# Reordering the expert step on the tensor and scalar engines: hidden-state transposes, gathers for the next step, the slot table and the first down projection

A Trainium2 kernel in raw Bass, reviewed for correctness before it was run.

## The reference

~~~python
import jax, jax.numpy as jnp
from jax import lax
import numpy as np
D_MODEL = 1024
BATCH = 1
SEQ = 256
DEPTH = 1
DEC_BATCH = 1
DEC_SEQ = 64
PAST_LEN = 256
CHUNK = 64
A_HEADS = 8
A_HEAD_DIM = 64
A_WIDTH = A_HEADS * A_HEAD_DIM
A_PAST_CHUNKS = 8
A_BAND = (A_PAST_CHUNKS + 1) * CHUNK
A_MAX_REL = 256
MLP_CHUNK = 128
MLP_GROUPS = 8
MLP_WIDTH = 512
MLP_GROUP_DIM = MLP_WIDTH // MLP_GROUPS
N_IN = 3 * A_WIDTH + 2 * MLP_WIDTH + 2 * D_MODEL
SPLIT_POINTS = (A_WIDTH, 2 * A_WIDTH, 3 * A_WIDTH, 3 * A_WIDTH + MLP_WIDTH,
                3 * A_WIDTH + 2 * MLP_WIDTH, 3 * A_WIDTH + 2 * MLP_WIDTH + D_MODEL)
N_EXPERTS = 64
TOP_K = 8
N_GROUPS = 8
TOPK_GROUPS = 4
EXPERT_DIM = 256
SHARED_DIM = 256
ROUTED_SCALE = 2.5
MOE_BLOCK = 256
PLE_DIM = 256
ALPHA = (2 * DEPTH) ** 0.25
BETA = (8 * DEPTH) ** -0.25
LN_EPS = 1e-5
kernel_name = 'streaming_hybrid_chunkattn_gmlp_moe_step'
def layer_norm(x, g, b):
    xf = x.astype(jnp.float32)
    xc = xf - xf.mean(-1, keepdims=True)
    var = jnp.mean(xc * xc, -1, keepdims=True)
    y = xc * lax.rsqrt(var + LN_EPS) * g.astype(jnp.float32) + b.astype(jnp.float32)
    return y.astype(x.dtype)
def relative_bias(table, rel):
    idx = jnp.clip(rel, -A_MAX_REL, A_MAX_REL) + A_MAX_REL
    return table[:, idx].astype(jnp.float32)
def chunk_attention_prompt(q, k, v, rel_table):
    b, s, h, dh = q.shape
    nc = s // CHUNK
    qc = q.reshape(b, nc, CHUNK, h, dh)
    pad = ((0, 0), (A_PAST_CHUNKS, 0), (0, 0), (0, 0), (0, 0))
    kp = jnp.pad(k.reshape(b, nc, CHUNK, h, dh), pad)
    vp = jnp.pad(v.reshape(b, nc, CHUNK, h, dh), pad)
    kb = jnp.concatenate([kp[:, w:w + nc] for w in range(A_PAST_CHUNKS + 1)], axis=2)
    vb = jnp.concatenate([vp[:, w:w + nc] for w in range(A_PAST_CHUNKS + 1)], axis=2)
    rel = (jnp.arange(A_BAND)[None, :] - A_PAST_CHUNKS * CHUNK) - jnp.arange(CHUNK)[:, None]
    bias = relative_bias(rel_table, rel)
    key_chunk = jnp.arange(nc)[:, None] - A_PAST_CHUNKS + jnp.arange(A_BAND)[None, :] // CHUNK
    valid = key_chunk >= 0
    sc = jnp.einsum('bnqhd,bnkhd->bnhqk', qc, kb).astype(jnp.float32) * (A_HEAD_DIM ** -0.5)
    sc = sc + bias[None, None]
    sc = jnp.where(valid[None, :, None, None, :], sc, -jnp.inf)
    pr = jax.nn.softmax(sc, axis=-1).astype(v.dtype)
    o = jnp.einsum('bnhqk,bnkhd->bnqhd', pr, vb)
    return o.reshape(b, s, h * dh)
def chunk_attention_sample(q, k, v, cache_k, cache_v, rel_table):
    b, t, h, dh = q.shape
    L = cache_k.shape[1]
    kk = jnp.concatenate([cache_k.astype(k.dtype), k], axis=1)
    vv = jnp.concatenate([cache_v.astype(v.dtype), v], axis=1)
    rel = jnp.arange(L + t)[None, :] - L - jnp.arange(t)[:, None]
    bias = relative_bias(rel_table, rel)
    sc = jnp.einsum('bqhd,bkhd->bhqk', q, kk).astype(jnp.float32) * (A_HEAD_DIM ** -0.5) + bias[None]
    pr = jax.nn.softmax(sc, axis=-1).astype(v.dtype)
    o = jnp.einsum('bhqk,bkhd->bqhd', pr, vv)
    return o.reshape(b, t, h * dh)
def spatial_gating(u, vn, w_s, b_s):
    b, t, _ = u.shape
    L = min(t, MLP_CHUNK)
    n = t // L
    w = w_s[:, :L, :L] * jnp.tril(jnp.ones((L, L), w_s.dtype))
    vc = vn.reshape(b, n, L, MLP_GROUPS, MLP_GROUP_DIM)
    mixed = jnp.einsum('gts,bnsgc->bntgc', w, vc) + b_s[:, :L].T[:, :, None]
    out = u.reshape(b, n, L, MLP_GROUPS, MLP_GROUP_DIM) * mixed
    return out.reshape(b, t, MLP_WIDTH).astype(u.dtype)
def moe_ffn(h, router_w, router_bias, exp_w1, exp_w3, exp_w2, sh_w1, sh_w3, sh_w2):
    t = h.shape[0]
    scores = jax.nn.sigmoid(jnp.dot(h.astype(jnp.float32), router_w.astype(jnp.float32)))
    sel = scores + router_bias.astype(jnp.float32)
    grp = sel.reshape(t, N_GROUPS, N_EXPERTS // N_GROUPS)
    grp_score = lax.top_k(grp, 2)[0].sum(-1)
    _, grp_idx = lax.top_k(grp_score, TOPK_GROUPS)
    grp_keep = (grp_idx[..., None] == jnp.arange(N_GROUPS)).any(axis=1)
    exp_keep = jnp.repeat(grp_keep, N_EXPERTS // N_GROUPS, axis=1)
    _, top_idx = lax.top_k(jnp.where(exp_keep, sel, -jnp.inf), TOP_K)
    top_w = jnp.take_along_axis(scores, top_idx, axis=-1)
    top_w = top_w / top_w.sum(-1, keepdims=True) * ROUTED_SCALE
    n_assign = t * TOP_K
    flat_e = top_idx.reshape(-1)
    flat_tok = jnp.repeat(jnp.arange(t, dtype=jnp.int32), TOP_K)
    flat_w = top_w.reshape(-1).astype(h.dtype)
    order = jnp.argsort(flat_e, stable=True)
    e_sorted = flat_e[order]
    counts = jnp.bincount(flat_e, length=N_EXPERTS)
    start = jnp.cumsum(counts) - counts
    padded = (counts + MOE_BLOCK - 1) // MOE_BLOCK * MOE_BLOCK
    pad_end = jnp.cumsum(padded)
    pad_start = pad_end - padded
    dest = pad_start[e_sorted] + jnp.arange(n_assign) - start[e_sorted]
    n_blocks = -(-n_assign // MOE_BLOCK) + N_EXPERTS
    n_slots = n_blocks * MOE_BLOCK
    slot_tok = jnp.zeros((n_slots,), jnp.int32).at[dest].set(flat_tok[order])
    slot_w = jnp.zeros((n_slots,), h.dtype).at[dest].set(flat_w[order])
    blk_e = jnp.minimum(jnp.searchsorted(pad_end, jnp.arange(n_blocks) * MOE_BLOCK, side='right'),
                        N_EXPERTS - 1)
    def expert_block(args):
        tok_b, w_b, e = args
        xb = h[tok_b]
        a = xb @ exp_w1[e]
        g = xb @ exp_w3[e]
        return ((jax.nn.silu(a) * g) @ exp_w2[e]) * w_b[:, None]
    y_slots = lax.map(expert_block, (slot_tok.reshape(n_blocks, MOE_BLOCK),
                                     slot_w.reshape(n_blocks, MOE_BLOCK), blk_e))
    routed = jax.ops.segment_sum(y_slots.reshape(n_slots, -1), slot_tok, num_segments=t)
    shared = (jax.nn.silu(h @ sh_w1) * (h @ sh_w3)) @ sh_w2
    return (routed + shared).astype(h.dtype)
def trunk_layer(x, p, cache_k, cache_v, w_in, rel_table, mlp_ln_g, mlp_ln_b, mlp_w_s, mlp_b_s,
                w_branch_a, w_branch_b, w_out, ln1_g, ln1_b, router_w, router_bias,
                exp_w1, exp_w3, exp_w2, sh_w1, sh_w3, sh_w2, ln2_g, ln2_b,
                ple_w_gate, ple_w_proj):
    b, t, d = x.shape
    z = x @ w_in
    q, k, v, u, vs, ga, gb = jnp.split(z, SPLIT_POINTS, axis=-1)
    q = q.reshape(b, t, A_HEADS, A_HEAD_DIM)
    k = k.reshape(b, t, A_HEADS, A_HEAD_DIM)
    v = v.reshape(b, t, A_HEADS, A_HEAD_DIM)
    if cache_k is None:
        oa = chunk_attention_prompt(q, k, v, rel_table)
        keep = min(A_PAST_CHUNKS * CHUNK, t)
        new_k, new_v = k[:, t - keep:], v[:, t - keep:]
    else:
        oa = chunk_attention_sample(q, k, v, cache_k, cache_v, rel_table)
        new_k, new_v = k, v
    un = jax.nn.gelu(u)
    vn = layer_norm(jax.nn.gelu(vs), mlp_ln_g, mlp_ln_b)
    ob = spatial_gating(un, vn, mlp_w_s, mlp_b_s)
    new_mlp_v = vn[:, ((t - 1) // MLP_CHUNK) * MLP_CHUNK:]
    mix = jax.nn.sigmoid(ga) * (oa @ w_branch_a) + jax.nn.sigmoid(gb) * (ob @ w_branch_b)
    x = layer_norm(ALPHA * x + mix @ w_out, ln1_g, ln1_b)
    ff = moe_ffn(x.reshape(b * t, d), router_w, router_bias, exp_w1, exp_w3, exp_w2,
                 sh_w1, sh_w3, sh_w2).reshape(b, t, d)
    x = layer_norm(ALPHA * x + ff, ln2_g, ln2_b)
    x = x + jax.nn.sigmoid(x @ ple_w_gate) * (p @ ple_w_proj)
    return x, new_k, new_v, new_mlp_v
def setup_inputs(seed: int = 0) -> dict:
    key = jax.random.key(seed)
    ks = jax.random.split(key, 40)
    f32 = jnp.float32
    def nrm(k, shape, scale=1.0):
        return jax.random.normal(k, shape, f32) * scale
    cache_rows = min(A_PAST_CHUNKS * CHUNK, PAST_LEN)
    return {
        'x_prompt': nrm(ks[0], (BATCH, SEQ, D_MODEL)),
        'x_sample': nrm(ks[1], (DEC_BATCH, DEC_SEQ, D_MODEL)),
        'cache_attn_k': nrm(ks[2], (DEPTH, DEC_BATCH, cache_rows, A_HEADS, A_HEAD_DIM)),
        'cache_attn_v': nrm(ks[3], (DEPTH, DEC_BATCH, cache_rows, A_HEADS, A_HEAD_DIM)),
        'p_prompt': nrm(ks[4], (DEPTH, BATCH, SEQ, PLE_DIM)),
        'p_sample': nrm(ks[5], (DEPTH, DEC_BATCH, DEC_SEQ, PLE_DIM)),
        'ln_in_g': 1.0 + nrm(ks[6], (D_MODEL,), 0.05),
        'ln_in_b': nrm(ks[7], (D_MODEL,), 0.05),
        'w_in': nrm(ks[8], (DEPTH, D_MODEL, N_IN), D_MODEL ** -0.5),
        'attn_rel_bias': nrm(ks[9], (DEPTH, A_HEADS, 2 * A_MAX_REL + 1), 0.1),
        'mlp_ln_g': 1.0 + nrm(ks[10], (DEPTH, MLP_WIDTH), 0.05),
        'mlp_ln_b': nrm(ks[11], (DEPTH, MLP_WIDTH), 0.05),
        'mlp_w_s': nrm(ks[12], (DEPTH, MLP_GROUPS, MLP_CHUNK, MLP_CHUNK), MLP_CHUNK ** -0.5),
        'mlp_b_s': 1.0 + nrm(ks[13], (DEPTH, MLP_GROUPS, MLP_CHUNK), 0.1),
        'w_branch_a': nrm(ks[14], (DEPTH, A_WIDTH, D_MODEL), A_WIDTH ** -0.5),
        'w_branch_b': nrm(ks[15], (DEPTH, MLP_WIDTH, D_MODEL), MLP_WIDTH ** -0.5),
        'w_out': nrm(ks[16], (DEPTH, D_MODEL, D_MODEL), BETA * D_MODEL ** -0.5),
        'ln1_g': 1.0 + nrm(ks[17], (DEPTH, D_MODEL), 0.05),
        'ln1_b': nrm(ks[18], (DEPTH, D_MODEL), 0.05),
        'router_w': nrm(ks[19], (DEPTH, D_MODEL, N_EXPERTS), D_MODEL ** -0.5),
        'router_bias': nrm(ks[20], (DEPTH, N_EXPERTS), 0.01),
        'exp_w1': nrm(ks[21], (DEPTH, N_EXPERTS, D_MODEL, EXPERT_DIM), D_MODEL ** -0.5),
        'exp_w3': nrm(ks[22], (DEPTH, N_EXPERTS, D_MODEL, EXPERT_DIM), D_MODEL ** -0.5),
        'exp_w2': nrm(ks[23], (DEPTH, N_EXPERTS, EXPERT_DIM, D_MODEL), BETA * EXPERT_DIM ** -0.5),
        'shared_w1': nrm(ks[24], (DEPTH, D_MODEL, SHARED_DIM), D_MODEL ** -0.5),
        'shared_w3': nrm(ks[25], (DEPTH, D_MODEL, SHARED_DIM), D_MODEL ** -0.5),
        'shared_w2': nrm(ks[26], (DEPTH, SHARED_DIM, D_MODEL), BETA * SHARED_DIM ** -0.5),
        'ln2_g': 1.0 + nrm(ks[27], (DEPTH, D_MODEL), 0.05),
        'ln2_b': nrm(ks[28], (DEPTH, D_MODEL), 0.05),
        'ple_w_gate': nrm(ks[29], (DEPTH, D_MODEL, D_MODEL), D_MODEL ** -0.5),
        'ple_w_proj': nrm(ks[30], (DEPTH, PLE_DIM, D_MODEL), PLE_DIM ** -0.5),
    }
def reference(x_prompt, x_sample, cache_attn_k, cache_attn_v, p_prompt, p_sample,
              ln_in_g, ln_in_b, w_in, attn_rel_bias, mlp_ln_g, mlp_ln_b, mlp_w_s, mlp_b_s,
              w_branch_a, w_branch_b, w_out, ln1_g, ln1_b, router_w, router_bias,
              exp_w1, exp_w3, exp_w2, shared_w1, shared_w3, shared_w2, ln2_g, ln2_b,
              ple_w_gate, ple_w_proj):
    xp = layer_norm(x_prompt, ln_in_g, ln_in_b)
    xs = layer_norm(x_sample, ln_in_g, ln_in_b)
    kp_l, vp_l, ks_l, vs_l, mp_l, ms_l = [], [], [], [], [], []
    for i in range(DEPTH):
        lw = (w_in[i], attn_rel_bias[i], mlp_ln_g[i], mlp_ln_b[i], mlp_w_s[i], mlp_b_s[i],
              w_branch_a[i], w_branch_b[i], w_out[i], ln1_g[i], ln1_b[i], router_w[i],
              router_bias[i], exp_w1[i], exp_w3[i], exp_w2[i], shared_w1[i], shared_w3[i],
              shared_w2[i], ln2_g[i], ln2_b[i], ple_w_gate[i], ple_w_proj[i])
        xp, kp, vp, mp = trunk_layer(xp, p_prompt[i], None, None, *lw)
        xs, ksn, vsn, msn = trunk_layer(xs, p_sample[i], cache_attn_k[i], cache_attn_v[i], *lw)
        kp_l.append(kp)
        vp_l.append(vp)
        ks_l.append(ksn)
        vs_l.append(vsn)
        mp_l.append(mp)
        ms_l.append(msn)
    return (xp, xs, jnp.stack(kp_l), jnp.stack(vp_l), jnp.stack(ks_l), jnp.stack(vs_l),
            jnp.stack(mp_l), jnp.stack(ms_l))
_drawn_inputs = setup_inputs
def setup_inputs(seed=0):
    import zlib
    import numpy as np
    out = dict(_drawn_inputs(seed))
    spreads = {}
    factors = {'attn_rel_bias': 3.143}
    for name, (base, spread) in spreads.items():
        noise = np.random.default_rng([zlib.crc32(name.encode()), seed]).standard_normal(out[name].shape)
        drawn = base * np.exp(spread * noise) if base else spread * noise
        out[name] = __import__('jax').numpy.asarray(drawn.astype(out[name].dtype))
    for name, factor in factors.items():
        out[name] = (out[name] * factor).astype(out[name].dtype)
    return out
~~~

## The kernel before

This version passed the check below.

Parts that the change does not touch are left out, as marked.

~~~python
from contextlib import ExitStack
import concourse.bass as bass
from concourse import mybir
F32 = mybir.dt.float32
F32R = mybir.dt.float32r
BF16 = mybir.dt.bfloat16
I32 = mybir.dt.int32
ALU = mybir.AluOpType
ACT = mybir.ActivationFunctionType
AX = mybir.AxisListType
ds = bass.ds
P = 128
ROWS = (128, 128, 64)
PAIRED = (128, 128, 128)
TOK = sum(ROWS)
HEADS, DH = 8, 64
EPS = 1e-5
ALPHA = 2.0 ** 0.25
SCALE = DH ** -0.5
ROUTED_SCALE = 2.5
MASKED = -1.0e30
def trunk_step(nc, x_prompt, x_sample, cache_k, cache_v, p_prompt, p_sample, ln_in_g, ln_in_b, w_in,
# ... lines 23 to 26 left out
    D = x_prompt.shape[2]
    KD = D // P
    N_IN = w_in.shape[2]
    CH = 256
    AW = HEADS * DH
    JW = AW // P
    NE = router_w.shape[2]
    HID = exp_w1.shape[3]
    GROUPS, PER_GROUP, KEEP_GROUPS = 8, NE // 8, 4
    SLOTS = 64
    PAIRS = NE // 2
    STEPS = PAIRS // 2
    MAX_ROUNDS = -(-TOK // SLOTS)
    TP = 3 * P
    REL = rel_bias.shape[2]
    PAD = 64
    PEXP = 2 * KD * HID + 2 * D
    Q0, K0, V0, U0, S0 = 0, 4, 8, 12, 16
    ZT = 28
    GATE_A = [V0 + j for j in range(4)] + [S0 + j for j in range(4)]
    GB0 = 20
    W_TILES = N_IN // P
    BRANCH_T = W_TILES
    OUT_T = BRANCH_T + KD
    SHARED_T = OUT_T + KD
    with ExitStack() as ctx:
        def sb(name, shape, dt=F32):
            return ctx.enter_context(nc.sbuf_tensor(name, shape, dt))
        def sem(name):
            return ctx.enter_context(nc.semaphore(name))
# ... lines 57 to 87 left out
        PS = ctx.enter_context(nc.psum_tensor("PS", [P, 8, 512], F32))
        def early(at, *shape, rows=P):
# ... lines 90 to 92 left out
            v = ring[0:rows, at:at + n]
            if len(shape) == 2:
                return v.rearrange("p (a b) -> p a b", a=shape[0])
            if len(shape) == 3:
                return v.rearrange("p (a b c) -> p a b c", a=shape[0], b=shape[1])
            return v
# ... lines 99 to 156 left out
        RW = PAD + REL
        rel_dram = nc.dram_tensor("rel_rows", (HEADS, P, RW), F32, kind="Internal")
# ... lines 159 to 172 left out
        w13_loaded = [[sem(f"w13_loaded{j}{half}") for half in range(2)] for j in range(2)]
        w2_loaded = [sem(f"w2_loaded{j}") for j in range(2)]
        ple_loaded = sem("ple_loaded")
        gate_loaded = sem("gate_loaded")
# ... lines 177 to 231 left out
        factor_set = sem("factor_set")
        early_added = sem("early_added")
        shared_ps = sem("shared_ps")
        mask_ready = sem("mask_ready")
# ... lines 236 to 252 left out
        hidT_ps = sem("hidT_ps")
        hidT_ready = sem("hidT_ready")
        y_ps = sem("y_ps")
        y_high = sem("y_high")
# ... lines 257 to 271 left out
        PLE_BANK = (4, 2, 6)
        EARLY = (4, 5)
        WARM = (16, 24, 10)
        GATE_GROUPS = ((0, 4), (4, 6), (6, 8))
        SCAT_BANK = (2, 3, 7, 0, 1, 7)
        CHUNK_STEPS = N_IN // CH // 2
        FIRST_STEPS = (S0 + JW) * P // CH // 2
        WL = 32
# ... lines 280 to 283 left out
        def _(sp):
# ... lines 285 to 289 left out
            w_in_v = w_in[0].rearrange("(p k) n -> p k n", k=KD)
            def load_chunk(c, first, second):
                sp.dma_start(wr[:, c, 0:4, :], first).then_inc(w_loaded[c], 16)
                sp.dma_start(wr[:, c, 4:KD, :], second).then_inc(w_loaded[c], 16)
            for c in range(2):
# ... lines 295 to 310 left out
            def down_loads(pair):
                for e in range(2):
                    o = (2 * pair + e) * PEXP + 2 * KD * HID
                    yield (ring[:, o:o + 2 * D], w2_v, e, w2_loaded[pair])
            first = [(2 * j, x) for j in range(2) for half in range(2) for x in up_loads(j, half)]
            first += [(2 * j, x) for j in range(2) for x in down_loads(j)]
            def first_expert_load(n=1):
                for _ in range(min(n, len(first))):
                    base, (dst, wv, e, s) = first.pop(0)
                    sp.dma_start(dst, wv[base + e]).then_inc(s, 16)
            wa_v = w_a[0].rearrange("(j p) n -> p j n", p=P)
# ... lines 322 to 346 left out
            for c, w in enumerate((sh_w1, sh_w3)):
# ... lines 348 to 350 left out
                first_expert_load()
            first_expert_load(len(first))
            sp.wait_ge(w_low, 2 * SHARED_T + 4)
            sp.dma_start(sw2, sh_w2[0].rearrange("(j p) d -> p j d", p=P)).then_inc(sw2_loaded, 16)
# ... lines 355 to 383 left out
            for g, (k0, k1) in enumerate(GATE_GROUPS):
                c = slice(P * k0, P * k1)
                for t in range(3):
                    sp.wait_ge(y_ready, 3 * g + t + 1)
                    out = y_prompt[0, P * t:P * (t + 1), c] if t < 2 else y_sample[0, :, c]
                    sp.dma_start(out, xs[0:ROWS[t], t, c]).then_inc(y_stored, 16)
            sp.wait_ge(y_stored, 16 * 3 * len(GATE_GROUPS))
        @block.gpsimd
        def _(pool):
# ... lines 393 to 413 left out
            pool.wait_ge(rel_stored, 16)
            def toeplitz(dst, rows, par, keys, first):
                src = bass.AP(tensor=rel_dram, offset=par * P * RW + first,
                              ap=[[RW - 1, rows], [2 * P * RW, 4], [1, keys]])
                pool.dma_start(dst, src).then_inc(bias_loaded, 16)
# ... lines 419 to 455 left out
        def _(act):
# ... lines 457 to 464 left out
            def norm_std(n):
                nc.scalar.preload_act_table(ACT.Sqrt)
                act.wait_ge(var_ready, n)
                nc.scalar.activation(std[:, :], vareps[:, :], ACT.Sqrt).then_inc(std_ready, 1)
            def high(tile, half, load, reused, place=None):
                place = (tile if place is None else place) % 4
                act.wait_ge(w_loaded[place // 2], load)
# ... lines 472 to 478 left out
            for tile in range(2):
                for half in range(2):
                    high(tile, half, WL, False)
            def high_xT(ps_sem, ready, bank):
                for t in range(3):
# ... lines 484 to 488 left out
            with act.Fori(0, FIRST_STEPS) as i:
                for b in range(4):
                    tile = 4 * i + b
                    for half in range(2):
                        high(tile + 2, half, WL * (i + 1) + WL * (b // 2), True, b + 2)
                    act.wait_ge(half_used, 2 * tile + 2)
                    nc.scalar.activation(zt[:, ds(tile, 1), :].rearrange("p o t -> p (o t)"), PS[:, b, 0:TOK], ACT.Copy)\
# ... lines 496 to 499 left out
            for t in range(3):
                act.wait_ge(tok_ps, 7 + t)
                nc.scalar.activation(vn[0:ROWS[t], t, :], PS[0:ROWS[t], (6, 7, 4)[t], :], ACT.Gelu_apprx_tanh)\
                    .then_inc(tok_ready_act, 1)
            act.wait_ge(proj_free, 4 + FIRST_STEPS * 4)
            nc.scalar.activation(obT, obT, ACT.Gelu_apprx_tanh).then_inc(gelu_u, 1)
            group = ((prob1, P), (prob0, P), (probs, DH))
            for i in range(4 * (CHUNK_STEPS - FIRST_STEPS)):
                tile = 4 * FIRST_STEPS + i
                for half in range(2):
                    high(tile + 2, half, WL * ((tile + 2) // 4 + 1), True)
                act.wait_ge(half_used, 2 * tile + 2)
                place = GATE_A[i] if i < KD else GB0 + i - KD
                nc.scalar.activation(zt[:, place, :], PS[:, i % 4, 0:TOK], ACT.Copy).then_inc(proj_free, 1)
                if i // 4 < 3:
                    t = i // 4
                    pr, n = group[t]
                    if i % 4 == 0:
                        act.wait_ge(negmax_ready, t + 1)
                    for h in (2 * (i % 4), 2 * (i % 4) + 1):
                        last = nc.scalar.activation(pr[:, h, :], pr[:, h, :], ACT.Exp, bias=snegmax[0:n, t, h:h + 1],
                                                    accum_out=ssum[0:n, t, h:h + 1])
                    if i % 4 == 3:
                        last.then_inc(exp_done, 1)
                if i == 12:
                    norm_std(2)
            act.wait_ge(proj_free, 4 + CHUNK_STEPS * 4)
            nc.scalar.activation(zt[:, V0:V0 + 4, :], zt[:, V0:V0 + 4, :], ACT.Sigmoid)
            nc.scalar.activation(zt[:, S0:ZT, :], zt[:, S0:ZT, :], ACT.Sigmoid).then_inc(sig_done, 1)
            act.wait_ge(mix_ready, 1)
            nc.scalar.activation(xT[:, 0, JW:KD, :], obT, ACT.Copy).then_inc(ob_high, 1)
            def turned_probs(j):
                act.wait_ge(probT_ps, j + 1)
                b = 4 if j % 2 == 0 else 0
                nc.scalar.activation(probT[:, j, 0:2, :], PS[:, b:b + 2, 0:384], ACT.Copy).then_inc(probT_act, 1)
            turned_probs(0)
            turned_probs(1)
            for j in range(4):
                act.wait_ge(oa_ps, j + 1)
                nc.scalar.activation(xT[:, 0, j, :], PS[:, 7 if j % 2 == 0 else 3, 0:TOK], ACT.Copy).then_inc(oa_high, 1)
                if j < 2:
                    turned_probs(j + 2)
            with act.Fori(0, 2) as i:
                for b in range(4):
                    for half in range(2):
                        high(BRANCH_T + 4 * i + b + 2, half, WL * (BRANCH_T // 4 + b // 2) + WL * (i + 1), True, b + 2)
            act.wait_ge(half_used, 2 * (BRANCH_T + KD))
            for tile in range(KD):
                act.wait_ge(branch_free, 4 + tile + 1)
                nc.scalar.activation(xT[:, 0, tile, :], mT[:, tile, :], ACT.Copy).then_inc(m_high, 1)
            with act.Fori(0, 2) as i:
                for b in range(4):
                    tile = OUT_T + 4 * i + b
                    for half in range(2):
                        high(tile + 2, half, WL * (OUT_T // 4 + b // 2) + WL * (i + 1), True, b + 2)
                    act.wait_ge(half_used, 2 * tile + 2)
                    nc.scalar.activation(woT[:, ds(4 * i + b, 1), :].rearrange("p o t -> p (o t)"), PS[:, b, 0:TOK], ACT.Copy)\
                        .then_inc(out_free, 1)
            act.wait_ge(route_loaded, 64)
            nc.scalar.activation(rparts[:, 0, :, :], rw, ACT.Copy)
            nc.scalar.activation(marks[:, 2 * KD * NE:2 * KD * NE + NE], rbias, ACT.Copy).then_inc(router_high, 1)
            norm_std(3)
            high_xT(x1T_ps, x1T_high, lambda t: 2 * t)
            act.wait_ge(logits_ps, 1)
            nc.scalar.activation(scoreT[0:NE, :], PS[0:NE, 6, 0:TOK], ACT.Sigmoid).then_inc(score_sig, 1)
            for tile in range(SHARED_T + 2, SHARED_T + 4):
                for half in range(2):
                    high(tile, half, WL * (tile // 4 + 1), True)
            for m in range(2):
                act.wait_ge(half_used, 2 * SHARED_T + 2 * m + 2)
                nc.scalar.activation(hsT[:, m, :], PS[:, m, 0:TOK], ACT.Silu).then_inc(shared_silu, 1)
            act.wait_ge(half_used, 2 * SHARED_T + 8)
            for t in range(3):
                x = xs[0:ROWS[t], t, :].rearrange("p (c k) -> p k c", k=KD)
                nc.scalar.activation(xrows[0:ROWS[t], 0, t, :, :], x, ACT.Copy).then_inc(xrows_high, 1)
            def gathered(n, g):
                act.wait_ge(gather_ps, 4 * n + g + 1)
                nc.scalar.activation(xgT[:, 2 * g:2 * g + 2, :].rearrange("p k s -> p (k s)"), PS[:, g % 2, :], ACT.Copy)\
                    .then_inc(gathered_ready, 1)
            for g in range(4):
                gathered(0, g)
            nc.scalar.preload_act_table(ACT.Silu)
            def expert_step(n, last=False):
                def silu(j):
                    act.wait_ge(up_done[j], 2 * n + 2)
                    nc.scalar.activation(act_h[:, j, :], PS[:, 2 + j, 0:HID], ACT.Silu).then_inc(silu_done, 1)
                def hidden_T(j):
                    act.wait_ge(hidT_ps, 2 * n + j + 1)
                    nc.scalar.activation(hidT[:, j, :, :].rearrange("p k s -> p (k s)"),
                                         PS[:, 4, HID * j:HID * (j + 1)], ACT.Copy).then_inc(hidT_ready, 1)
                def high(j, half):
                    act.wait_ge(y_ps, 4 * n + 2 * j + half + 1)
                    nc.scalar.activation(ysplit[:, j, 0, 512 * half:512 * half + 512], PS[:, 5 + half, :], ACT.Copy)\
                        .then_inc(y_high, 1)
                silu(0)
                hidden_T(0)
                silu(1)
                if not last:
                    gathered(n + 1, 0)
                    gathered(n + 1, 1)
                hidden_T(1)
                high(0, 0)
                high(0, 1)
                if not last:
                    gathered(n + 1, 2)
                    gathered(n + 1, 3)
                high(1, 0)
                high(1, 1)
            with act.Fori(0, STEPS - 1) as i:
                expert_step(i)
            act.wait_ge(rounds_ready, 1)
            more = act.value_load(rounds_i[0:1, 0:1], min_val=0, max_val=MAX_ROUNDS - 1)
            with act.If(more > 0):
                with act.Fori(0, more) as r:
                    with act.Fori(0, STEPS) as i:
                        expert_step(r * STEPS + i + STEPS - 1)
            expert_step(more * STEPS + STEPS - 1, last=True)
            act.wait_ge(pT_ps, 1)
            nc.scalar.activation(pT, PS[:, 5:7, 0:TOK], ACT.Copy).then_inc(pT_ready, 1)
            act.wait_ge(gate_loaded, 32)
            act.wait_ge(scat_ps, (more + 1) * (6 * STEPS))
            for tile in range(2):
                for half in range(2):
                    nc.scalar.activation(split[:, 2 * tile + half, 0, :].rearrange("p (k n) -> p k n", k=4),
                                         gate_w[half][:, :, P * tile:P * (tile + 1)], ACT.Copy).then_inc(gate_high, 1)
            norm_std(4)
            def embedding(t):
                act.wait_ge(ple_ps, t + 1)
                nc.scalar.activation(ple[0:ROWS[t], t, :], PS[0:ROWS[t], PLE_BANK[t]:PLE_BANK[t] + 2, :].rearrange("p b s -> p (b s)"),
                                     ACT.Copy).then_inc(ple_ready, 1)
            embedding(0)
            embedding(1)
            high_xT(x2T_ps, x2T_high, lambda t: 2 * t)
            embedding(2)
            nc.scalar.preload_act_table(ACT.Sigmoid)
            def high_gate(tile, place, reused):
                for half in range(2):
                    if reused:
                        act.wait_ge(gate_used, 2 * tile - 4 + half + 1)
                    nc.scalar.activation(split[:, 2 * place + half, 0, :].rearrange("p (k n) -> p k n", k=4),
                                         gate_w[half][:, :, ds(P * tile, P)], ACT.Copy).then_inc(gate_high, 1)
            with act.Fori(0, KD // 2 - 1) as i:
                for b in range(2):
                    tile = 2 * i + b
                    high_gate(tile + 2, b, True)
                    act.wait_ge(gate_used, 2 * tile + 2)
                    nc.scalar.activation(sgT[:, ds(tile, 1), :].rearrange("p o t -> p (o t)"), PS[:, b, 0:TOK], ACT.Sigmoid)\
                        .then_inc(gate_sig, 1)
            for tile in range(KD - 2, KD):
                act.wait_ge(gate_used, 2 * tile + 2)
                nc.scalar.activation(sgT[:, tile, :], PS[:, tile % 2, 0:TOK], ACT.Sigmoid).then_inc(gate_sig, 1)
        @block.vector
        def _(dve):
            steps = {dve_step: 0, dve_last_step: 0}
            own = [dve_step]
            def step(ins):
                ins.then_inc(own[0], 1)
                steps[own[0]] += 1
                return steps[own[0]]
            def after(n):
                dve.wait_ge(own[0], n)
            def norm_statistics(x, width, rows_loaded=None):
                halves = width // 512
                for t in range(3):
                    if rows_loaded:
                        dve.wait_ge(rows_loaded[t], 16)
                    for h in range(halves):
                        ins = nc.vector.bn_stats(stats[0:ROWS[t], t, h, :], x[0:ROWS[t], t, 512 * h:512 * h + 512])
                    done = step(ins)
                after(done)
                for t in range(3):
                    done = step(nc.vector.bn_aggr(meanvar[0:ROWS[t], t, :], stats[0:ROWS[t], t, 0:halves, :].rearrange("p a b -> p (a b)")))
                after(done)
                nc.vector.tensor_scalar(vareps[:, :], meanvar[:, :, 1], EPS, None, ALU.add).then_inc(var_ready, 1)
            def centre(x, vec, t):
                return step(nc.vector.scalar_tensor_tensor(
                    out=x[0:ROWS[t], t, :], in0=x[0:ROWS[t], t, :], scalar=meanvar[0:ROWS[t], t, 0:1],
                    in1=vec[0:ROWS[t], 0, :], op0=ALU.subtract, op1=ALU.mult))
            def inverse_std(n):
                dve.wait_ge(std_ready, n)
                return step(nc.vector.reciprocal(rstd[:, :], std[:, :]))
            def scale(x, vec, t):
                nc.vector.scalar_tensor_tensor(
                    out=x[0:ROWS[t], t, :], in0=x[0:ROWS[t], t, :], scalar=rstd[0:ROWS[t], t:t + 1],
                    in1=vec[0:ROWS[t], 1, :], op0=ALU.mult, op1=ALU.add).then_inc(ln_done, 1)
            def norm(x, width, vec, loaded, n, rows_loaded=None):
                norm_statistics(x, width, rows_loaded)
                dve.wait_ge(*loaded)
                centre(x, vec, 0)
                inverse = inverse_std(n)
                centred = centre(x, vec, 1)
                after(inverse)
                scale(x, vec, 0)
                last = centre(x, vec, 2)
                after(centred)
                scale(x, vec, 1)
                after(last)
                scale(x, vec, 2)
            def low(tile, half, place=None):
                place = (tile if place is None else place) % 4
                c = place // 2
                raw = wr[:, c, 4 * half:4 * half + 4, P * (place % 2):P * (place % 2) + P]
# ... lines 702 to 909 left out
            picks(0, pick_bf, pick_bf_ready)
            nc.vector.memset(acc_factor[:, 0:EARLY[0]], ALPHA)
            nc.vector.memset(acc_factor[:, EARLY[0]:6], 1.0).then_inc(factor_set, 1)
            dve.wait_ge(xrows_ready, 3)
            for i, q in enumerate(EARLY):
                dve.wait_ge(shared_ps, i + 1)
                t, half = q // 2, q % 2
                a = acc[0:ROWS[t], t, 512 * half:512 * half + 512]
                nc.vector.scalar_tensor_tensor(out=a, in0=a, scalar=ALPHA, in1=PS[0:ROWS[t], 5 + i, :], op0=ALU.mult, op1=ALU.add)\
                    .then_inc(early_added, 1)
            dve.wait_ge(table_ps, 1)
            slot_values()
# ... lines 922 to 924 left out
            def expert_step(n, expert, last=False):
# ... lines 926 to 945 left out
                dve.wait_ge(factor_set, n + 1)
                dve.wait_ge(early_added, len(EARLY))
                for q in range(6):
                    t, half = q // 2, q % 2
# ... lines 950 to 997 left out
        def _(pe):
# ... lines 999 to 1019 left out
            def products(out, s, k0, start, stop, ready=None):
# ... lines 1021 to 1027 left out
                return ins
            def project(first, end, free, freed=0):
                with pe.Fori(first, end) as i:
                    for b in range(4):
                        pe.wait_ge(free, 4 * (i - first + freed) + b + 1)
                        for half in range(2):
                            pe.wait_ge(w_low, 2 * (4 * i + b) + half + 1)
                            products(PS[:, b, 0:TOK], 2 * (b % 2) + half, 4 * half, half == 0, half == 1).then_inc(half_used, 1)
            def rows_of(first, t, bank):
                for j in range(JW):
                    ins = pe.transpose(PS[0:ROWS[t], bank, P * j:P * (j + 1)], zt[:, first + j, cols(t)], ident[:, :])
                ins.then_inc(tok_ps, 1)
            def head(tile, h, c):
# ... lines 1041 to 1171 left out
                    products(PS[:, b, 0:TOK], 2 * (b % 2) + half, 4 * half, half == 0, half == 1).then_inc(half_used, 1)
            shared_tile(0, (0,))
            pe.wait_ge(score_sig, 1)
            for t in range(3):
                ins = pe.transpose(PS[0:ROWS[t], 7, NE * t:NE * (t + 1)], scoreT[0:NE, cols(t)], ident[0:NE, 0:NE])
            ins.then_inc(scores_turned, 1)
            shared_tile(0, (1,))
            shared_tile(1)
            shared_tile(2)
            for t in range(3):
                pe.wait_ge(mask_ready, t + 1)
                for u in range(t + 1):
                    lhs = tri[0:ROWS[u], 0:ROWS[t]] if u == t else onesb[:, 0:ROWS[t]]
                    pe.matmul(PS[0:ROWS[t], 7, NE * t:NE * (t + 1)], lhs, mask[0:ROWS[u], u, :], start=(u == 0), stop=(u == t))
            for t in range(3):
                ins = pe.matmul(PS[:, 7, 3 * NE:4 * NE], onesb[0:ROWS[t], :], mask[0:ROWS[t], t, :], start=(t == 0), stop=(t == 2))
            ins.then_inc(pos_ps, 1)
            shared_tile(3)
            pe.sem_inc(acc_added, 1)
            def gather(n, g):
                for k in range(2):
                    for part, t in ((0, 0), (1, 0), (0, 1), (1, 1), (0, 2)):
                        ins = pe.matmul(PS[:, g % 2, 256 * k:256 * k + 256], xrows[:, part, t, 2 * g + k, :],
                                        pick[:, t, :], start=(t == 0 and part == 0), stop=(t == 2))
                ins.then_inc(gather_ps, 1)
            def slot_table(expert):
                for j in range(2):
                    for t in range(3):
                        ins = pe.matmul(PS[:, 4, 10 * j:10 * j + 10], pick_bf[0:ROWS[t], t, P * j:P * (j + 1)],
                                        attrs[0:ROWS[t], t, ds(expert + 2 * j, 2), :].rearrange("p e f -> p (e f)"),
                                        start=(t == 0), stop=(t == 2))
                ins.then_inc(table_ps, 1)
            def shared_down(q, bank, start, stop):
                t, half = q // 2, q % 2
                for m in range(2):
                    ins = pe.matmul(PS[0:ROWS[t], bank, :], hsT[:, m, cols(t)], sw2[:, m, 512 * half:512 * half + 512],
                                    start=(start and m == 0), stop=(stop and m == 1))
                return ins
            def expert_step(n, expert, first=False, last=False):
                def up(j, ks):
                    for k in ks:
                        if k % 4 == 0:
                            pe.wait_ge(w13_loaded[j][k // 4], 64 * (n + 1))
                        for e in range(2):
                            c = slice(64 * e, 64 * e + 64)
                            ins = pe.matmul(PS[c, 2 + j, :], xgT[:, k, P * j + 64 * e:P * j + 64 * e + 64], w13(j, e, k),
                                            start=(k == 0), stop=(k == KD - 1))
                        if k % 4 == 3:
                            ins.then_inc(up_done[j], 1)
                def turn_hidden(j):
                    pe.wait_ge(hid_ready, 2 * n + j + 1)
                    for k in range(2):
                        ins = pe.transpose(PS[:, 4, HID * j + P * k:HID * j + P * (k + 1)], hid[:, j, k::2], ident[:, :])
                    ins.then_inc(hidT_ps, 1)
                def down(j, half):
                    for k in range(2):
                        for e in range(2):
                            c = slice(64 * e, 64 * e + 64)
                            ins = pe.matmul(PS[c, 5 + half, :], hidT[:, j, k, c], w2(j, e, k, half), start=(k == 0), stop=(k == 1))
                    ins.then_inc(y_ps, 1)
                def gather_next(g):
                    if g >= 2:
                        pe.wait_ge(gathered_ready, 4 * n + g + 3)
                    gather(n + 1, g)
                def scatter(q, j):
                    t, half = q // 2, q % 2
                    for part in range(2):
                        ins = pe.matmul(PS[:, SCAT_BANK[q], :], scat[:, j, P * t:P * (t + 1)],
                                        ysplit[:, j, part, 512 * half:512 * half + 512],
                                        start=(j == 0 and part == 0 and not (last and q in (2, 3))),
                                        stop=(j == 1 and part == 1))
                    if first and j == 0 and q < 2:
                        shared_down(q, SCAT_BANK[q], False, False)
                    if j == 1:
                        ins.then_inc(scat_ps, 1)
                if first:
                    pe.wait_ge(shared_hid, 2)
                    pe.wait_ge(sw2_loaded, 16)
                    for b, q in enumerate(EARLY):
                        shared_down(q, 5 + b, True, True).then_inc(shared_ps, 1)
                    pe.wait_ge(pick_ready, 3)
                    pe.wait_ge(xrows_ready, 3)
                    gather(0, 0)
                    gather(0, 1)
                    pe.wait_ge(pick_bf_ready, 3)
                    slot_table(0)
                    for g in range(4):
                        pe.wait_ge(gathered_ready, g + 1)
                        up(0, range(2 * g, 2 * g + 2))
                        if g < 2:
                            gather(0, g + 2)
                else:
                    pe.wait_ge(gathered_ready, 4 * n + 4)
                    pe.wait_ge(acc_added, 6 * n - 3)
                    up(0, range(KD))
                up(1, range(4))
                turn_hidden(0)
                up(1, range(4, KD))
                pe.wait_ge(acc_added, 6 * n + 1)
                if not last:
                    pe.wait_ge(pick_ready, 3 * n + 6)
                    gather_next(0)
                    gather_next(1)
                else:
                    shared_down(2, SCAT_BANK[2], True, False)
                turn_hidden(1)
                pe.wait_ge(hidT_ready, 2 * n + 1)
                pe.wait_ge(w2_loaded[0], 32 * (n + 1))
                if first:
                    pe.wait_ge(early_added, len(EARLY))
                down(0, 0)
                down(0, 1)
                if last:
                    shared_down(3, SCAT_BANK[3], True, False)
                if not last:
                    gather_next(2)
                    gather_next(3)
                pe.wait_ge(hidT_ready, 2 * n + 2)
                if not last:
                    pe.wait_ge(pick_bf_ready, 3 * n + 6)
                    slot_table(expert)
                ahead, before = (5, 3) if last else (3, 0)
                if last:
                    pe.wait_ge(y_high, 4 * n + 2)
                    pe.wait_ge(y_low, 4 * n + 2)
                    pe.wait_ge(scat_ready, 2 * n + 2)
                    for q in range(before):
                        scatter(q, 0)
                pe.wait_ge(w2_loaded[1], 32 * (n + 1))
                for half in range(2):
                    pe.wait_ge(y_high, 4 * n + half + 1)
                    pe.wait_ge(y_low, 4 * n + half + 1)
                    down(1, half)
                if not last:
                    pe.wait_ge(scat_ready, 2 * n + 2)
                for q in range(before, ahead):
                    scatter(q, 0)
                for q in range(6):
                    if q == 3 and not last:
                        pe.wait_ge(gathered_ready, 4 * n + 8)
                    if q == 5:
                        pe.wait_ge(acc_added, 6 * n + 4)
                    if q >= ahead:
                        scatter(q, 0)
                    pe.wait_ge(y_high, 4 * n + 3 + (q > 0))
                    pe.wait_ge(y_low, 4 * n + 3 + (q > 0))
                    scatter(q, 1)
            expert_step(0, 4, first=True)
            with pe.Fori(1, STEPS - 1) as i:
                expert_step(i, 4 * i + 4)
            more = pe.value_load(rounds_i[0:1, 0:1], min_val=0, max_val=MAX_ROUNDS - 1)
            with pe.If(more > 0):
                with pe.Fori(0, more) as r:
                    with pe.Fori(0, STEPS) as i:
                        expert_step(r * STEPS + i + STEPS - 1, 4 * i)
            expert_step(more * STEPS + STEPS - 1, None, last=True)
            pe.wait_ge(ple_loaded, 48)
            for t in range(3):
                for m in range(2):
                    ins = pe.transpose(PS[:, 5 + m, cols(t)], p_tok[0:ROWS[t], t, P * m:P * (m + 1)], ident[0:ROWS[t], 0:ROWS[t]])
            ins.then_inc(pT_ps, 1)
            pe.wait_ge(pT_ready, 1)
            def embed(t):
                for half in range(2):
                    for m in range(2):
                        ins = pe.matmul(PS[0:ROWS[t], PLE_BANK[t] + half, :], pT[:, m, cols(t)], proj_w[:, m, 512 * half:512 * half + 512],
                                        start=(m == 0), stop=(m == 1))
                ins.then_inc(ple_ps, 1)
            embed(0)
            pe.wait_ge(acc_added, (more + 1) * (6 * STEPS) + 1)
            embed(1)
            for t in range(3):
                pe.wait_ge(ln_done, 10 + t)
                if t:
                    pe.wait_ge(ple_ready, 2)
                transpose_rows(xs, t, 2 * t, x2T_ps)
            embed(2)
            pe.wait_ge(x2T_ready, 3)
            pe.sem_inc(gate_sig, 2)
            def gate_turn(g):
                k0, k1 = GATE_GROUPS[g]
                pe.wait_ge(gate_sig, 2 + k1)
                if g == 2:
                    pe.wait_ge(y_ready, 3)
                for t in range(3):
                    for j in range(k0, k1):
                        ins = pe.transpose(PS[0:ROWS[t], 2 + 3 * (g % 2) + t, P * (j - k0):P * (j - k0 + 1)], sgT[:, j, cols(t)],
                                           ident[:, :])
                    ins.then_inc(gate_rows, 1)
            for tile in range(KD):
                pe.wait_ge(gate_sig, tile + 1)
                for half in range(2):
                    pe.wait_ge(gate_low, 2 * tile + half + 1)
                    products(PS[:, tile % 2, 0:TOK], 2 * (tile % 2) + half, 4 * half, half == 0, half == 1).then_inc(gate_used, 1)
                for g in range(2):
                    if tile == GATE_GROUPS[g][1]:
                        gate_turn(g)
            gate_turn(2)
_INS = ["x_prompt", "x_sample", "cache_attn_k", "cache_attn_v", "p_prompt", "p_sample", "ln_in_g", "ln_in_b", "w_in",
        "attn_rel_bias", "mlp_ln_g", "mlp_ln_b", "mlp_w_s", "mlp_b_s", "w_branch_a", "w_branch_b", "w_out", "ln1_g", "ln1_b",
        "router_w", "router_bias", "exp_w1", "exp_w3", "exp_w2", "shared_w1", "shared_w3", "shared_w2", "ln2_g", "ln2_b",
        "ple_w_gate", "ple_w_proj"]
def kernel(**inputs):
    import numpy as _np
    import concourse.bacc as _bacc
    from concourse import mybir as _mybir
    from concourse.bass_utils import run_bass_kernel_spmd as _run
    x, s = inputs["x_prompt"].shape, inputs["x_sample"].shape
    kv = inputs["cache_attn_k"].shape
    width = inputs["mlp_ln_g"].shape[-1]
    outs = [x, s, (1, x[0], x[1], *kv[3:]), (1, x[0], x[1], *kv[3:]), (1, s[0], s[1], *kv[3:]), (1, s[0], s[1], *kv[3:]),
            (1, x[0], 128, width), (1, s[0], s[1], width)]
    nc = _bacc.Bacc("TRN2", target_bir_lowering=False, num_devices=1)
    arrays, args = {}, []
    for name in _INS:
        a = _np.ascontiguousarray(inputs[name])
        arrays[f"in_{name}_dram"] = a
        args.append(nc.dram_tensor(f"in_{name}_dram", a.shape, _mybir.dt.from_np(a.dtype), kind="ExternalInput").ap())
    for i, shape in enumerate(outs):
        args.append(nc.dram_tensor(f"out_{i}_dram", shape, _mybir.dt.float32, kind="ExternalOutput").ap())
    trunk_step(nc, *args)
    r = _run(nc, [arrays], core_ids=[0])
    return tuple(r.results[0][f"out_{i}_dram"] for i in range(len(outs)))
~~~

## The change

The change regroups the work of one expert step so that the tensor engine runs both up projections without a break, then the first two gathers of the next step, then both hidden-state transposes back to back. The remaining gathers and the slot table follow, and the first pair's down projection comes after them. The scalar engine's queue takes the matching order: both SiLUs, two gather copies, both hidden copies, two gather copies, then the high halves of the outputs. The aim is to let each cross-engine round trip hide behind independent matmuls.

~~~diff
--- before.py
+++ after.py
@@ -591,19 +591,19 @@
                     act.wait_ge(y_ps, 4 * n + 2 * j + half + 1)
                     nc.scalar.activation(ysplit[:, j, 0, 512 * half:512 * half + 512], PS[:, 5 + half, :], ACT.Copy)\
                         .then_inc(y_high, 1)
                 silu(0)
-                hidden_T(0)
                 silu(1)
                 if not last:
                     gathered(n + 1, 0)
                     gathered(n + 1, 1)
+                hidden_T(0)
                 hidden_T(1)
-                high(0, 0)
-                high(0, 1)
                 if not last:
                     gathered(n + 1, 2)
                     gathered(n + 1, 3)
+                high(0, 0)
+                high(0, 1)
                 high(1, 0)
                 high(1, 1)
             with act.Fori(0, STEPS - 1) as i:
                 expert_step(i)
@@ -1263,25 +1263,18 @@
                 else:
                     pe.wait_ge(gathered_ready, 4 * n + 4)
                     pe.wait_ge(acc_added, 6 * n - 3)
                     up(0, range(KD))
-                up(1, range(4))
-                turn_hidden(0)
-                up(1, range(4, KD))
+                up(1, range(KD))
                 pe.wait_ge(acc_added, 6 * n + 1)
                 if not last:
                     pe.wait_ge(pick_ready, 3 * n + 6)
                     gather_next(0)
                     gather_next(1)
                 else:
                     shared_down(2, SCAT_BANK[2], True, False)
+                turn_hidden(0)
                 turn_hidden(1)
-                pe.wait_ge(hidT_ready, 2 * n + 1)
-                pe.wait_ge(w2_loaded[0], 32 * (n + 1))
-                if first:
-                    pe.wait_ge(early_added, len(EARLY))
-                down(0, 0)
-                down(0, 1)
                 if last:
                     shared_down(3, SCAT_BANK[3], True, False)
                 if not last:
                     gather_next(2)
@@ -1289,8 +1282,13 @@
                 pe.wait_ge(hidT_ready, 2 * n + 2)
                 if not last:
                     pe.wait_ge(pick_bf_ready, 3 * n + 6)
                     slot_table(expert)
+                pe.wait_ge(w2_loaded[0], 32 * (n + 1))
+                if first:
+                    pe.wait_ge(early_added, len(EARLY))
+                down(0, 0)
+                down(0, 1)
                 ahead, before = (5, 3) if last else (3, 0)
                 if last:
                     pe.wait_ge(y_high, 4 * n + 2)
                     pe.wait_ge(y_low, 4 * n + 2)
~~~

## The check

The check is the build for the chip, then a run in the instruction-level simulator with its race detector on. The run must end, and the outputs must be finite and agree with the reference within bounds. The ways it can end:

A. it passes
B. a data race: two accesses to the same memory (SBUF, PSUM or DRAM) that nothing orders, a PSUM bank conflict among them
C. a semaphore race: a wait that different increments can meet, or an increment or clear that is not ordered with a wait and can change what the wait sees
D. deadlock or hang: instructions wait on each other for ever, whether the build finds the cycle, the simulator stops, or the run times out
E. NaN or inf turns up in an output or on the way
F. wrong values: finite, but they differ from the reference by more than the check allows
G. a read of memory that was never written or still holds another tile's data, or an access out of bounds
H. the build refuses the kernel: no space, an operand or instruction that the hardware rules do not allow, or a check of the builder such as low-precision accumulation
I. the chip stops the program with an error

## The review, before the run

**PSUM bank 4, the hidden-state transposes (least trusted).** `turn_hidden(j)` writes `PS[:, 4, HID * j + P * k:...]`. Pair 0 fills columns 0–255 and pair 1 fills columns 256–511 of the same 2 KiB bank, on all 128 partitions. The scalar engine reads each half in `hidden_T(j)`.

In the old order the scalar queue ran `silu(0)`, `hidden_T(0)`, `silu(1)`. The tensor engine's wait `hid_ready >= 2n+2` needs the vector product for pair 1, which follows `silu(1)`. That put the pair 1 transpose after the `hidden_T(0)` read, although no wait names it.

In the new order `silu(1)` comes before `hidden_T(0)`, so `hid_ready = 2n+2` says nothing about that read. The tensor engine issues `turn_hidden(0)` and `turn_hidden(1)` back to back. `hidden_T(0)` waits only for `hidT_ps >= 2n+1`, which the first transpose group gives. The next tensor-engine wait on `hidT_ready` comes after both transposes.

No path runs either way between the read of columns 0–255 and the write of columns 256–511. The bytes are disjoint, but bank and quadrants are the same. The Trainium skill's PSUM page says that a TensorE write and a ScalarE read there collide even at disjoint columns.

Timing does not reliably hide it. In the last step no `gathered` copies stand between `silu(1)` and `hidden_T(0)`. The scalar read can start as soon as `hidT_ps` rises, just as the tensor engine moves to pair 1. In other steps two 512-column copies stand in between, each about as long as a few transposes.

**Bank 4, slot table.** `slot_table` writes columns 0–19 after `hidT_ready >= 2n+2`, so both scalar reads are done. Safe.

**Slot table before the down projection.** `pick_bf_ready >= 3n+6` is now awaited before `down(0, *)`. If the vector engine ran its low halves for pair 0 before building `pick_bf`, it would need `y_high`, hence `y_ps`, and the two engines would wait on each other. That vector order is not shown. This is the second doubt.

**Gathers.** `gather_next(2)` needs `gathered_ready >= 4n+5` and `gather_next(3)` needs `4n+6`. These are the two copies that the scalar engine makes before `hidden_T(0)`. The scalar order (gathered 0, 1, hidden 0, 1, gathered 2, 3, high) matches the tensor order, so no cycle appears between those two engines. Banks 0 and 1 are written again only after their copies.

**xgT.** `gathered(n+1, 0)` overwrites `xgT` after `gather_ps >= 4n+5`, which follows every `up` of step n in program order. Safe.

**Counts.** `up(1, range(KD))` still increments `up_done[1]` at k = 3 and k = 7, so `2 * n + 2` holds. `hidT_ps` and `hidT_ready` rise by 2 per step and `y_ps` by 4. `gather_ps` rises by 4 per gathered set. These totals are unchanged in the first, looped, extra-round and last steps.

**hidT.** `down(0, *)` now waits for `hidT_ready >= 2n+2`, which covers the removed `2n+1`. The next step's `hidden_T` follows the old down projections through tensor program order and `hidT_ps`. Safe.

**Banks 5 and 6.** `down(0, *)` keeps the `early_added` wait in the first step. `down(1, half)` keeps `y_high` and `y_low`. In the last step the first three scatters keep their waits. Safe.

**Weights.** `w2_loaded[0]` is awaited later than before but still ahead of its first use. No load for the next step is needed before `down(0, *)`.

**Numerics, shapes, build.** Operands, accumulation flags and dtypes are untouched, and no new tile is read. If the bank rule were ignored, the values should be the old ones.

Chances: A 0.17, B 0.65, C 0.02, D 0.11, E 0.01, F 0.02, G 0.01, H 0.005, I 0.005.

Forecast: B

## The result

The version failed with a data race.

~~~text
PsumBankConflict: PSUM bank conflict (core 0): Activation READ(PS) and the earlier PE WRITE(PS) both use PSUM bank 4, partitions 0-31, and nothing orders them: the earlier instruction is PE instruction #1836 and engine Activation is only synchronized with PE instructions through #1834. Two engines may not access one 2048-byte PSUM bank within the same 32-partition quadrant at the same time, reads included and whether or not their bytes overlap (here partitions 0-127 on PE and 0-127 on Activation): the bank is one single-ported RAM per partition and the hardware does not arbitrate. On trn2 the NEFF runs to completion and NRT reports TRAINIUM_NC_ERROR_TYPE_PSUM_COLLISION (NRT_EXEC_COMPLETED_WITH_ERR, code 1004), a colliding read can return corrupted data and a colliding Activation or DVE write is mostly dropped; measured for every pairing of a PE write, an Activation read or write and a DVE read or write in one block, clean across quadrants and across banks. Order the two with a semaphore wait, or put them on different banks. (neuron-cc's scheduler fences such pairs, in a pass concourse does not run; Tile serializes the accesses to each PSUM bank.)
Prior Instruction I-3734 :  PE Matmult out=[dt.float32@PS_set+2432:[[4096, 128], [1, 128]]] in=[dt.float32@ident_set:[[128, 128], [1, 128]], dt.float32@z_set+4865:[[8960, 128], [2, 128]]] start_tensor_calc=True stop_tensor_calc=True is_transpose=True tile_size=(128, 128) tile_position=(0, 0)  update:S[hidT_ps]++1
Current Instruction I-1053 : ACT Activation wait:S[hidT_ps]>=R[Activation_tmp_1050] out=[dt.float32@z_set+5120:[[8960, 128], [1, 256]]] in=[dt.float32@PS_set+2048:[[4096, 128], [1, 256]], 0, 1, 0] func=ActivationFunctionType.Copy  update:S[hidT_ready]++1
~~~

## The repair

A later version passed the same check. Against the failing version:

~~~diff
--- before.py
+++ after.py
@@ -577,33 +577,32 @@
                 nc.scalar.activation(xgT[:, 2 * g:2 * g + 2, :].rearrange("p k s -> p (k s)"), PS[:, g % 2, :], ACT.Copy)\
                     .then_inc(gathered_ready, 1)
             for g in range(4):
                 gathered(0, g)
             nc.scalar.preload_act_table(ACT.Silu)
             def expert_step(n, last=False):
                 def silu(j):
                     act.wait_ge(up_done[j], 2 * n + 2)
                     nc.scalar.activation(act_h[:, j, :], PS[:, 2 + j, 0:HID], ACT.Silu).then_inc(silu_done, 1)
-                def hidden_T(j):
-                    act.wait_ge(hidT_ps, 2 * n + j + 1)
-                    nc.scalar.activation(hidT[:, j, :, :].rearrange("p k s -> p (k s)"),
-                                         PS[:, 4, HID * j:HID * (j + 1)], ACT.Copy).then_inc(hidT_ready, 1)
+                def hidden_T():
+                    act.wait_ge(hidT_ps, n + 1)
+                    nc.scalar.activation(hidT[:, :, :, :].rearrange("p a k s -> p (a k s)"), PS[:, 4, :], ACT.Copy)\
+                        .then_inc(hidT_ready, 1)
                 def high(j, half):
                     act.wait_ge(y_ps, 4 * n + 2 * j + half + 1)
                     nc.scalar.activation(ysplit[:, j, 0, 512 * half:512 * half + 512], PS[:, 5 + half, :], ACT.Copy)\
                         .then_inc(y_high, 1)
                 silu(0)
                 silu(1)
                 if not last:
                     gathered(n + 1, 0)
                     gathered(n + 1, 1)
-                hidden_T(0)
-                hidden_T(1)
+                hidden_T()
                 if not last:
                     gathered(n + 1, 2)
                     gathered(n + 1, 3)
                 high(0, 0)
                 high(0, 1)
                 high(1, 0)
                 high(1, 1)
             with act.Fori(0, STEPS - 1) as i:
                 expert_step(i)
@@ -1212,22 +1211,23 @@
                     for k in ks:
                         if k % 4 == 0:
                             pe.wait_ge(w13_loaded[j][k // 4], 64 * (n + 1))
                         for e in range(2):
                             c = slice(64 * e, 64 * e + 64)
                             ins = pe.matmul(PS[c, 2 + j, :], xgT[:, k, P * j + 64 * e:P * j + 64 * e + 64], w13(j, e, k),
                                             start=(k == 0), stop=(k == KD - 1))
                         if k % 4 == 3:
                             ins.then_inc(up_done[j], 1)
-                def turn_hidden(j):
-                    pe.wait_ge(hid_ready, 2 * n + j + 1)
-                    for k in range(2):
-                        ins = pe.transpose(PS[:, 4, HID * j + P * k:HID * j + P * (k + 1)], hid[:, j, k::2], ident[:, :])
+                def turn_hidden():
+                    pe.wait_ge(hid_ready, 2 * n + 2)
+                    for j in range(2):
+                        for k in range(2):
+                            ins = pe.transpose(PS[:, 4, HID * j + P * k:HID * j + P * (k + 1)], hid[:, j, k::2], ident[:, :])
                     ins.then_inc(hidT_ps, 1)
                 def down(j, half):
                     for k in range(2):
                         for e in range(2):
                             c = slice(64 * e, 64 * e + 64)
                             ins = pe.matmul(PS[c, 5 + half, :], hidT[:, j, k, c], w2(j, e, k, half), start=(k == 0), stop=(k == 1))
                     ins.then_inc(y_ps, 1)
                 def gather_next(g):
                     if g >= 2:
@@ -1266,26 +1266,25 @@
                     up(0, range(KD))
                 up(1, range(KD))
                 pe.wait_ge(acc_added, 6 * n + 1)
                 if not last:
                     pe.wait_ge(pick_ready, 3 * n + 6)
                     gather_next(0)
                     gather_next(1)
                 else:
                     shared_down(2, SCAT_BANK[2], True, False)
-                turn_hidden(0)
-                turn_hidden(1)
+                turn_hidden()
                 if last:
                     shared_down(3, SCAT_BANK[3], True, False)
                 if not last:
                     gather_next(2)
                     gather_next(3)
-                pe.wait_ge(hidT_ready, 2 * n + 2)
+                pe.wait_ge(hidT_ready, n + 1)
                 if not last:
                     pe.wait_ge(pick_bf_ready, 3 * n + 6)
                     slot_table(expert)
                 pe.wait_ge(w2_loaded[0], 32 * (n + 1))
                 if first:
                     pe.wait_ge(early_added, len(EARLY))
                 down(0, 0)
                 down(0, 1)
                 ahead, before = (5, 3) if last else (3, 0)
~~~

## Which parts matter

Each of these was run through the same check:

- only the part of the repair at lines 1282 to 1282 (from `pe.wait_ge(hidT_ready, 2 * n + 2)`) of the failing version: failed with a data race, as before
- the repair without its part at lines 1282 to 1282 (from `pe.wait_ge(hidT_ready, 2 * n + 2)`) of the failing version: deadlocked ("DeadlockException: Deadlock detected! / simulate(): machine quiescent with 11 timeline(s) still parked — deadlock: /   core 0 I-1065: parked on SemWait { wait: SyncWait { sync_type: semaphore, id: 204, ant_name: Some("y_ps"), wait_mode: sem_ge_reg, wait_value: None, wait_reg: Some("Activation_tmp_1062") }, receive_overhead_ns: 8 }")

## Why

**The lines.** `turn_hidden(j)` writes `PS[:, 4, HID * j + P * k:HID * j + P * (k + 1)]`. With HID = 256 and P = 128, pair 0 fills columns 0–255 of bank 4 and pair 1 fills columns 256–511. `hidden_T(j)` reads the matching half after `act.wait_ge(hidT_ps, 2 * n + j + 1)`. Both halves are one bank on all 128 partitions.

**Before the change.** The scalar queue held `silu(0)`, `hidden_T(0)`, `silu(1)`. Pair 1's transposes wait for `hid_ready` at 2n+2. If the vector engine raises that only after `silu(1)`, the wait also implied that `hidden_T(0)` had finished. The vector lines are left out above, but the earlier version passing agrees with this. No wait named that dependence.

**After the change.** `silu(1)` stands ahead of `hidden_T(0)`, so `hid_ready` at 2n+2 no longer says anything about the read. The tensor engine issues `turn_hidden(0)` and `turn_hidden(1)` in sequence. Its next wait on the reader, `pe.wait_ge(hidT_ready, 2 * n + 2)`, comes after both. The read needs only 2n+1, which pair 0 alone supplies.

**The message.** The scalar read starts at `PS_set+2048` and covers 256 columns: bank 4, columns 0–255, which is `hidden_T(0)`. The tensor write goes to `PS_set+2432`, which is 2048 + 256 + 128: pair 1, k = 1, the transpose that carries `hidT_ps`. The scalar engine is synchronized through #1834 and the write is #1836. That fits #1834 being pair 0's last transpose, with pair 1's two transposes as the next two instructions.

**The repair.** `turn_hidden()` now waits for `hid_ready` at 2n+2, runs all four transposes and increments `hidT_ps` once. `hidden_T()` waits for n+1 and reads the whole bank in one copy. The read therefore follows every transpose, and no later transpose is left to run beside it. The slot table, the next tensor write to that bank where there is one, still waits for the read. This is a real ordering of the two accesses, not a way to silence the check.

`pe.wait_ge(hidT_ready, n + 1)` matches the new count of one increment per step. Alone it left the race as it was, because it stands after both transpose groups.

**The repair without that line deadlocked.** The tensor engine's code order is the transposes, gathers 2 and 3, `pe.wait_ge(hidT_ready, 2 * n + 2)`, then `down(0, 0)`. The scalar order is `hidden_T()`, gathered copies 2 and 3, then `high(0, 0)`. At n = 0 the tensor wait needs 2 and only 1 has been given. The second increment belongs to the next step's `hidden_T()`, behind `high(0, 0)`. That copy waits on `y_ps`, which `down(0, 0)` raises behind the tensor engine's wait. The report prints the scalar side, parked on `y_ps`; the tensor side is counted from the code.

**No part in the fault.** The later `down(0, *)`, the earlier `slot_table`, the moved `high` calls and the unbroken `up(1, range(KD))` all remain in the version that passed.

**Not settled.** The wait value is in a register, so it does not itself show the loop trip. A smaller repair might be `pe.wait_ge(hidT_ready, 2 * n + 1)` before `turn_hidden(1)`, or `hidden_T(0)` waiting for 2n+2 (both not run).

## On a chip

It can do harm on a chip: the Trainium skill's page "PSUM — Partial Sum Buffer" reports, measured on trn2, that a TensorE write and a ScalarE read in one bank and quadrant at the same time raise a collision error (status 1004) even at disjoint columns, and that the colliding read mostly returns wrong data. The tool message also names status 1004 and says that a colliding read can return corrupted data. Whether the two instructions of this kernel would overlap in time on a given run is not shown.

## The review in hindsight

The review was right, and it named the bank, the two instructions and the lost ordering that the tool then reported. The deciding step was to ask what pair 1's `hid_ready` wait had implied in the old scalar order: "That put the pair 1 transpose after the `hidden_T(0)` read, although no wait names it." It then found that moving `silu(1)` forward cut that chain. It also applied the rule by bank and quadrant instead of by byte, so the disjoint columns did not close the question.

The paragraph on timing was not needed for the forecast. The report is about missing order: it compares the write's number with the last tensor instruction that the scalar engine is synchronized with.

The second doubt, that the vector order might make `slot_table` before `down(0, *)` deadlock, could not be closed from the printed lines. The repaired version keeps that order and ran to its end.

## What to carry to other kernels

When a change moves instructions within one engine's queue, list which orderings on other engines held only because of the old position, and find a wait that still gives each of them. For PSUM, make that list by bank and 32-partition quadrant: two column halves of one bank on the same partitions, one being written by one engine while the other is read by another engine, need an order even though no byte is shared. When several increments are merged into one, change every wait on that semaphore with them; here the merge with the old count left in place deadlocked.
